# A change to a kernel

A Trainium2 kernel in raw Bass. Each change is traced through the code before it is run; then its result is given, and at the end why.

## The inputs

From the reference program:

~~~python
D_MODEL = 1024
BATCH = 1
SEQ = 512
DEPTH = 1
DEC_BATCH = 8
DEC_SEQ = 1
PAST_LEN = 4096
PAGE_SIZE = 128
D_A = D_MODEL
D_B = D_MODEL
N_MEM = 256
N_XHEADS = 4
D_XHEAD = D_MODEL // N_XHEADS
D_X = N_XHEADS * D_XHEAD
N_BRANCH = 3
K_A = 3
K_B = 31
D_FF = -(-8 * D_MODEL // (3 * 256)) * 256
SPLIT_SIZES = (D_A, D_A, D_A, D_B, D_B, D_X, N_BRANCH * D_MODEL)
D_IN = sum(SPLIT_SIZES)
EPS = 1e-6
kernel_name = "gated_branch_conv_xattn_decoder_step"
_drawn_inputs = setup_inputs
def setup_inputs(seed: int = 0) -> dict:
    key = jax.random.key(seed)
    ks = jax.random.split(key, 32)
    f32 = jnp.float32
    def nrm(k, shape, scale):
        return jax.random.normal(k, shape, f32) * scale
    def gain(k, shape):
        return 1.0 + 0.05 * jax.random.normal(k, shape, f32)
    L = DEPTH
    return {
        "x_prompt": nrm(ks[0], (BATCH, SEQ, D_MODEL), 1.0),
        "x_sample": nrm(ks[1], (DEC_BATCH, DEC_SEQ, D_MODEL), 1.0),
        "mem_prompt": nrm(ks[2], (BATCH, N_MEM, D_MODEL), 1.0),
        "cache_mem_k": nrm(ks[3], (L, DEC_BATCH, N_MEM, N_XHEADS, D_XHEAD), 1.0),
        "cache_mem_v": nrm(ks[4], (L, DEC_BATCH, N_MEM, N_XHEADS, D_XHEAD), 1.0),
        "state_conv_a": nrm(ks[5], (L, DEC_BATCH, K_A - 1, D_A), 1.0),
        "state_conv_b": nrm(ks[6], (L, DEC_BATCH, K_B - 1, D_B), 1.0),
        "norm_mix": gain(ks[7], (L, D_MODEL)),
        "w_in": nrm(ks[8], (L, D_MODEL, D_IN), D_MODEL ** -0.5),
        "b_gate": nrm(ks[9], (L, N_BRANCH * D_MODEL), 0.1),
        "conv_a_w": nrm(ks[10], (L, K_A, D_A), K_A ** -0.5),
        "w_out_a": nrm(ks[11], (L, D_A, D_MODEL), D_A ** -0.5),
        "conv_b_w": nrm(ks[12], (L, K_B, D_B), K_B ** -0.5),
        "conv_b_bias": nrm(ks[13], (L, D_B), 0.1),
        "ln_b_g": gain(ks[14], (L, D_B)),
        "ln_b_b": nrm(ks[15], (L, D_B), 0.1),
        "w_out_b": nrm(ks[16], (L, D_B, D_MODEL), D_B ** -0.5),
        "norm_mem": gain(ks[17], (L, D_MODEL)),
        "w_k": nrm(ks[18], (L, D_MODEL, N_XHEADS, D_XHEAD), D_MODEL ** -0.5),
        "w_v": nrm(ks[19], (L, D_MODEL, N_XHEADS, D_XHEAD), D_MODEL ** -0.5),
        "w_out_x": nrm(ks[20], (L, D_X, D_MODEL), D_X ** -0.5),
        "w_o": nrm(ks[21], (L, D_MODEL, D_MODEL), D_MODEL ** -0.5),
        "norm_ffn": gain(ks[22], (L, D_MODEL)),
        "w_ff_gate": nrm(ks[23], (L, D_MODEL, D_FF), D_MODEL ** -0.5),
        "w_ff_up": nrm(ks[24], (L, D_MODEL, D_FF), D_MODEL ** -0.5),
        "w_ff_down": nrm(ks[25], (L, D_FF, D_MODEL), D_FF ** -0.5),
        "norm_final": gain(ks[26], (D_MODEL,)),
    }
def setup_inputs(seed=0):
    import zlib
    import numpy as np
    out = dict(_drawn_inputs(seed))
    spreads = {}
    factors = {'ln_b_g': 3.178}
    for name, (base, spread) in spreads.items():
        noise = np.random.default_rng([zlib.crc32(name.encode()), seed]).standard_normal(out[name].shape)
        drawn = base * np.exp(spread * noise) if base else spread * noise
        out[name] = __import__('jax').numpy.asarray(drawn.astype(out[name].dtype))
    for name, factor in factors.items():
        out[name] = (out[name] * factor).astype(out[name].dtype)
    return out
~~~

## The kernel

This version passes the check below. Parts that the changes do not touch are left out, as marked.

~~~python
import itertools
from contextlib import ExitStack
import numpy as np
import concourse.bass as bass
from concourse import mybir
P = 128
D = 1024
KT = D // P
TP, TS = 512, 8
TOK = TP + TS
HALF = TOK // 2
N_MEM, NH, DH = 256, 4, 256
K_A, K_B = 3, 31
D_FF = 2816
FT = D_FF // P
CW = 256
HK = KT // 2
EPS = 1e-6
BATCHES = ((0, 2), (2, 4), (4, 7))
PAD = K_B - 1
SLOT = PAD + TOK
SG = 2 + TOK
MA = 16
WARM = 16
COL_AB, COL_AC, COL_AX, COL_BV, COL_BG, COL_Q, COL_GATE = (n * D for n in range(7))
BR_A, BR_B, BR_X = range(3)
(R_CB, R_MIX, R_BG, R_CA, R_CBIAS, R_LNG, R_LNB, R_FFN, R_MEM, R_ALL) = (
    0, 31, 32, 35, 38, 39, 40, 41, 42, 43)
PAR = R_MEM * KT
C_KV, C_B, C_Q, C_CX, C_X, C_BA, C_A, C_GB, C_OB, C_WO, C_F, C_D, C_END = (
    0, 8, 16, 20, 28, 36, 40, 48, 52, 56, 60, 82, 94)
C_DMA = C_B + 2
def number_uses():
    T, n = {}, 0
    def use(name, count=1):
        nonlocal n
        T[name] = n
        n += count
# ... lines 39 to 86 left out
def decoder_step(nc, x_prompt, x_sample, mem_prompt, cache_mem_k, cache_mem_v, state_conv_a,
# ... lines 88 to 92 left out
    ALU, ACT, AX = mybir.AluOpType, mybir.ActivationFunctionType, mybir.AxisListType
    T = number_uses()
    def chunks(w):
        return w.rearrange("(k p) n -> p k n", p=P)
# ... lines 97 to 100 left out
    wfg, wfu, wfd = (chunks(w[0]) for w in (w_ff_gate, w_ff_up, w_ff_down))
    kcache, vcache = (c[0].rearrange("s m h e -> (s m) (h e)").rearrange("(p a) c -> p a c", a=MA)
                      for c in (cache_mem_k, cache_mem_v))
    kout, vout = (o[0, 0].rearrange("m h e -> m (h e)").rearrange("(t p) c -> p t c", p=P)
# ... lines 105 to 108 left out
    sc_dram = nc.dram_tensor("sc_scratch", [NH, P, MA], f32).ap()
    p_dram = nc.dram_tensor("p_scratch", [NH, P, MA], f32).ap()
    SB_ROWS = TS * PAD // 2
    base = -(-nc.sbuf_base // 32) * 32
    used = {}
    def align(off):
        return -(-off // 32) * 32
    def at(name, shape, dt, off):
        size = 4 * int(np.prod(shape[1:]))
        used[name] = off + size
        return nc.alloc_sbuf_tensor_at(name, shape, dt, offset=base + off)
    CH_B = KT * CW * 4
    o_raw, o_wh, o_wl = 0, 2 * CH_B, 4 * CH_B
    o_bh = 6 * CH_B
    ACTV = KT * TOK
    BIG = 3 * ACTV
    o_bl = o_bh + 4 * BIG
    o_ub = o_bl + 4 * BIG
    o_mg = align(o_ub + 4 * (KT + 1) * SLOT)
    o_h = o_mg + 4 * ACTV
    o_sm = o_h + 4 * ACTV
    w_raw = at("w_raw", [P, 2, KT, CW], f32, o_raw)
    w_h = at("w_h", [P, 2, KT, CW], f32r, o_wh)
    w_l = at("w_l", [P, 2, KT, CW], f32r, o_wl)
    big_h = at("big_h", [P, BIG], f32r, o_bh)
    big_l = at("big_l", [P, BIG], f32r, o_bl)
    def part(big, n, words=ACTV, inner=TOK, skip=0):
        return big[:, n * ACTV + skip:n * ACTV + skip + words].rearrange("p (k t) -> p k t", t=inner)
    xn = [part(b, 0) for b in (big_h, big_l)]
    br = [part(b, 1) for b in (big_h, big_l)]
    zb = [part(b, 2) for b in (big_h, big_l)]
    mn = [part(b, 1, KT * N_MEM, N_MEM) for b in (big_h, big_l)]
    kT = [part(b, 2, KT * N_MEM, N_MEM) for b in (big_h, big_l)]
    vM = [part(b, 2, 2 * D, D, KT * N_MEM) for b in (big_h, big_l)]
    mid = [b[:, 0:FT * TOK].rearrange("p (k t) -> p k t", t=TOK) for b in (big_h, big_l)]
    mid_f = [b[:, 0:FT * TOK] for b in (big_h, big_l)]
    o_p2h, o_p2l = o_bh + 8 * ACTV, o_bl + 8 * ACTV
    x_st = at("x_st", [P, 4, D], f32, o_bh)
    xT = at("xT", [P, KT, TOK], f32, o_bl)
    nrm_2 = at("nrm_2", [P, KT, P], f32, o_p2h)
    xs_st = at("xs_st", [TS, D], f32, o_ub)
    hsum = at("hsum", [P, TOK], f32, o_p2l + 4 * D)
    tail = 4 * FT * TOK
    rms = at("rms", [P, TOK], f32, o_bh + tail)
    sgf = at("sgf", [P, 2, TOK], f32, o_bl + tail)
    ubyb = at("ubyb", [P, KT + 1, SLOT], f32, o_ub)
    merged = at("merged", [P, KT, TOK], f32, o_mg)
    yA = at("yA", [P, KT, TOK], f32, o_h)
    sgB = at("sgB", [P, KT, TOK], f32, o_h)
    h_sb = at("h_sb", [P, KT, TOK], f32, o_h)
    stage = [at(f"stage{n}", [P, D], f32, o_ub + 4 * D * n if n < 8 else o_h + 4 * D * (n - 6))
             for n in range(10)]
    par = at("par", [P, 3, P], f32, o_h)
    kv_f = at("kv_f", [P, 2, 2, CW], f32, o_h + 4 * D)
    gm_row = at("gm_row", [KT, P], f32, o_h + 8 * D)
    q_hl = [at(f"q_{n}", [P, 2, TOK], f32r, o_h + 8 * TOK * i) for i, n in enumerate("hl")]
    pt_hl = [at(f"pt_{n}", [P, 2, TP], f32r, o_h + 16 * TOK + 8 * TP * i) for i, n in enumerate("hl")]
    k_st = at("k_st", [P, MA, DH], f32, o_mg)
    v_st = [at("v_st0", [P, MA, DH], f32, o_mg), at("v_st1", [P, MA, DH], f32, o_p2h)]
    o_acc = at("o_acc", [P, 2, 2, DH], f32, o_p2l)
    ln_sum = at("ln_sum", [P, TOK], f32, o_p2l)
    uao = at("uao", [TS + 2, D], f32, o_p2h)
    hg = [at(f"hg_{n}", [P, KT, TOK], f32r, o_ub + 4 * ACTV * i) for i, n in enumerate("hl")]
    y_st = at("y_st", [P, 4, D], f32, o_ub)
    ys_st = at("ys_st", [TS, D], f32, o_ub + 16 * D)
    gfin = at("gfin", [P, D], f32, o_ub + 20 * D)
    junk = at("junk", [P, D], f32, o_ub + 24 * D)
    o = o_sm
    sg = at("sg", [P, 2, SG], f32, o)
    p_f = at("p_f", [P, 4, N_MEM], f32, o)
    nrm_t = at("nrm_t", [P, KT, P], f32, o)
    ubo = at("ubo", [PAD + TS, D], f32, o)
    o = align(o + 8 * SG)
    qrep = at("qrep", [P, 2, DH], f32, o)
    p32 = at("p32", [NH * TS, N_MEM], f32, o)
    o += 8 * DH
    ident = at("ident", [P, P], f32, o)
    o += 4 * P
    prm = at("prm", [P, R_ALL, KT], f32, o)
    o += 4 * KT * R_ALL
    ysb = at("ysb", [P, KT, TS], f32, o)
    o += 4 * KT * TS
    ysa = at("ysa", [P, KT, TS], f32, o)
    o += 4 * KT * TS
    ua_tail = at("ua_tail", [P, KT, TS + 2], f32, o)
    o += 4 * KT * (TS + 2)
    sc = at("sc", [P, NH, MA], f32, o)
    o += 256
    pT = at("pT", [P, NH, MA], f32, o)
    o += 256
    sel = at("sel", [P, TS], f32, o)
    o += 32
# ... lines 201 to 206 left out
    mx32, nb32, rsum32, rrec32 = (st[0:NH * TS, 32 + n:33 + n] for n in range(4))
    ssy, rfin, t_ = st[:, 36:51], st[:, 51:56], st[:, 56:64]
    assert base + o <= nc.sbuf_usable_end, (base + o, nc.sbuf_usable_end)
    junk_norm = at("junk_norm", [P, D], f32, o_bh + 4 * (ACTV + KT * N_MEM))
    def flat(t):
        return t[:, :, :].rearrange("p a b -> p (a b)")
    prm_f, ubyb_f, merged_f, yA_f = flat(prm), flat(ubyb), flat(merged), flat(yA)
    def param(tile, row):
        if isinstance(tile, int):
            return prm[:, row, tile:tile + 1]
        return prm_f[:, bass.ds(tile + row * KT, 1)]
    ctx = ExitStack()
    with ctx:
        acc = [ctx.enter_context(nc.psum_tensor(f"acc{n}", [P, 2, 512], f32)) for n in range(4)]
        def sem(name):
            return ctx.enter_context(nc.semaphore(name))
        acc_done = sem("acc_done")
        acc_read = sem("acc_read")
# ... lines 225 to 234 left out
        const_made = sem("const_made")
        ident_made = sem("ident_made")
        stats_clear = sem("stats_clear")
        table_loaded = sem("table_loaded")
        refined = sem("refined")
        sumsq = sem("sumsq")
        meansq = sem("meansq")
        rootsq = sem("rootsq")
        row_scaled = sem("row_scaled")
        nrm_hi = sem("nrm_hi")
        nrm_lo = sem("nrm_lo")
        kv_hi = sem("kv_hi")
        mv_hi = sem("mv_hi")
        kv_lo = sem("kv_lo")
        kv_stored = [sem("kv_stored0"), sem("kv_stored1")]
        state_sum = sem("state_sum")
        pads = sem("pads")
        b_sig = sem("b_sig")
        ubo_stored = sem("ubo_stored")
        q_hi = sem("q_hi")
        at_hi = sem("at_hi")
        at_exp = sem("at_exp")
        at_max = sem("at_max")
        at_step = sem("at_step")
        k_loaded = [sem("k_loaded0"), sem("k_loaded1")]
        v_loaded = [[sem(f"v_loaded{h}{n}") for n in range(2)] for h in range(2)]
        k_used = sem("k_used")
        sel_made = sem("sel_made")
        sc_out = sem("sc_out")
        sc_rows = sem("sc_rows")
        p_out = sem("p_out")
        p_cols = sem("p_cols")
        v_step = sem("v_step")
        ss_max = sem("ss_max")
        ss_exp = sem("ss_exp")
        ss_step = sem("ss_step")
        cv_step = sem("cv_step")
        cs_step = sem("cs_step")
        c_copied = sem("c_copied")
        u_used = sem("u_used")
        ca_step = sem("ca_step")
# ... lines 276 to 314 left out
        def halves(use):
            return acc[use % 4][:, :, 0:HALF]
        def turn(c):
            if isinstance(c, int):
                return (c - C_DMA) // 2 + 1
            i, per_pass, offset = c
            return i * (per_pass // 2) + ((offset - C_DMA) // 2 + 1)
        def ob(n):
            return T[f"ob{n // 2}"] + n % 2
        z_tmp = [ubyb[:, KT, 0:TOK], sg[:, 0, 0:TOK]]
        def two(ap):
            return ap.rearrange("p (h t) -> p h t", h=2)
        def f(ap):
            return ap.bitcast(f32)
        @block.sync
        def _(sp):
            def load(c, slot, src, col, k0=0, kn=KT):
                if isinstance(c, int) and c < C_DMA + 2:
                    if c >= 2:
                        sp.wait_ge(w_sub, 2 * c - 2)
                else:
                    sp.wait_ge(w_rest[slot], turn(c) * 16 - 16)
                sp.dma_start(w_raw[:, slot, 0:kn, :], src[:, k0:k0 + kn, bass.ds(col, CW)]) \
                    .then_inc(w_loaded[slot], 16)
            def rows(n, src):
                count = src.shape[0]
                sp.dma_start(stage[n][0:count, :], src).then_inc(row_in[n], 16)
            def x_rows(n):
                rows(2 + n, x_prompt[0, n * P:(n + 1) * P, :])
# ... lines 344 to 362 left out
            def pairs(c0, bodies, sources):
                with sp.Fori(0, bodies) as i:
                    for j in range(4):
                        src, col = sources[j % 2]
                        load((i, 4, c0 + j), j % 2, src, i * (2 * CW) + (col + (j // 2) * CW))
# ... lines 368 to 382 left out
            for j in range(4):
                load(C_WO + j, j % 2, wo, j * CW)
            sp.dma_start(conv_b_sample[0, :, 0:PAD - 1, :], state_conv_b[0, :, 1:PAD, :]).then_inc(stored, 16)
            sp.dma_start(conv_a_sample[0, :, 0:1, :], state_conv_a[0, :, 1:2, :]).then_inc(stored, 16)
            with sp.Fori(0, FT // 2) as i:
# ... lines 388 to 393 left out
            for s in range(2):
                sp.wait_ge(kv_stored[s], 16 * 4)
            sp.wait_ge(ubo_stored, 32)
            sp.wait_ge(uao_stored, 32)
            sp.wait_ge(y_out, 16 * 5)
        @block.gpsimd
        def _(pool):
# ... lines 401 to 409 left out
            nc.gpsimd.affine_select(out=sel[:, :], in_=sel[:, :], compare_op=ALU.is_ge, fill=0.0, base=0,
                                    pattern=[[-MA, TS]], channel_multiplier=1).then_inc(sel_made, 1)
            pool.wait_ge(sel_made, 2)
            nc.gpsimd.affine_select(out=sel[:, :], in_=sel[:, :], compare_op=ALU.is_ge, fill=0.0, base=MA - 1,
                                    pattern=[[MA, TS]], channel_multiplier=-1).then_inc(sel_made, 1)
            for c in range(C_DMA):
                if c >= 2:
# ... lines 417 to 428 left out
        def _(act):
            def done(use):
                act.wait_ge(acc_done, use + 1)
            def hi_part(slot):
                for s in range(2):
                    ks = slice(s * HK, (s + 1) * HK)
                    nc.scalar.activation(w_h[:, slot, ks, :], w_raw[:, slot, ks, :], ACT.Copy).then_inc(w_hi, 1)
            def negative(slot):
                nc.scalar.activation(w_l[:, slot, :, :], w_raw[:, slot, :, :], ACT.Copy, scale=-1.0).then_inc(w_neg, 1)
            def split(c, slot, last_use=None):
                act.wait_ge(w_loaded[slot], (c // 2 + 1) * 16)
                if c >= 2:
                    act.wait_ge(hi_used, c - 1)
                hi_part(slot)
                if c >= C_DMA:
                    done(last_use)
                    negative(slot)
            def split_in_loop(i, per_body, c0, j, last_use):
                act.wait_ge(w_loaded[j % 2], i * (8 * per_body) + 16 * ((c0 + j) // 2 + 1))
                act.wait_ge(hi_used, i * per_body + (c0 + j - 1))
                hi_part(j % 2)
                done(last_use)
                negative(j % 2)
            act.wait_ge(stats_clear, 1)
            nc.scalar.activation(rfin[:, 0:1], rfin[:, 0:1], ACT.Sqrt).then_inc(table_loaded, 1)
            act.dma_start(gm_row[:, :], norm_mem.rearrange("a (k p) -> (a k) p", p=P)).then_inc(gm_in, 16)
            def parameters(w, row, count, first=0):
                src = w.rearrange("r (t p) -> (r t) p", p=P)
                a = row * KT + first
                act.dma_start(par[a % P:a % P + count, a // P, :], src[first:first + count, :]).then_inc(prow_in, 16)
# ... lines 459 to 464 left out
            def squares(n, rows):
                act.wait_ge(row_in[n], 16)
                act.wait_ge(sumsq, n)
                nc.scalar.activation(junk_norm[0:rows, :], stage[n][0:rows, :], ACT.Square,
                                     accum_out=ss[0:rows, n:n + 1]).then_inc(sumsq, 1)
            def norm_tile(use, dst, cols, rows, src=nrm_t):
                act.wait_ge(acc_read, use + 1)
                nc.scalar.activation(dst[:, :, cols], src[:, :, 0:rows], ACT.Copy).then_inc(nrm_hi, 1)
# ... lines 473 to 481 left out
            def root(batch, a, b):
                act.wait_ge(meansq, batch + 1)
                nc.scalar.activation(rs_[:, a:b], ss[:, a:b], ACT.Sqrt).then_inc(rootsq, 1)
# ... lines 485 to 511 left out
            def load_k(h, u):
                act.dma_start(k_st[:, u * TS:(u + 1) * TS, :], kcache[:, u * TS:(u + 1) * TS, h * DH:(h + 1) * DH]) \
                    .then_inc(k_loaded[u], 16)
            act.wait_ge(state_sum, 3)
            for p in range(4):
                u0 = T["b"] + 4 * p
                split(C_B + 2 * p + 1, 1, u0 - 1)
                for j in range(2):
                    done(u0 + j)
                    act.wait_ge(acc_read, u0)
                    nc.scalar.activation(two(sg[:, j, 2:SG]), halves(u0 + j), ACT.Sigmoid).then_inc(b_sig, 1)
                split(C_B + 2 * p + 2, 0, u0 + 1)
                if p >= 2:
                    load_k(0, p - 2)
            def probs_t(h):
                use = T[f"pt{h}"]
                done(use)
                nc.scalar.activation(pt_hl[0][:, :, :], acc[use % 4][:, :, :], ACT.Copy).then_inc(at_hi, 1)
            def out_t(h):
                use = T[f"o{h}"]
                done(use)
                nc.scalar.activation(br[0][:, 2 * h:2 * h + 2, 0:TP], acc[use % 4][:, :, :], ACT.Copy) \
                    .then_inc(at_hi, 1)
            for s in range(2):
                act.wait_ge(kv_stored[s], 16 * 4)
            def q_part(h, j):
                use = T[f"q{h}{j}"]
                done(use)
                if h and j == 0:
                    done(T[f"s{h - 1}"])
                nc.scalar.activation(two(q_hl[0][:, j, :]), halves(use), ACT.Copy).then_inc(q_hi, 1)
            for h in range(NH):
                split(C_Q + h + 1, (h + 1) % 2, T["b"] + 15 if h == 0 else T[f"q{h - 1}1"])
                q_part(h, 0)
                if h:
                    probs_t(h - 1)
                q_part(h, 1)
                if h == 0:
                    act.wait_ge(acc_read, T["btail"] + 1)
                    act.dma_start(conv_b_prompt[0, 0], ubo[0:PAD, :]).then_inc(ubo_stored, 16)
                    act.dma_start(conv_b_sample[0, :, PAD - 1, :], ubo[PAD:PAD + TS, :]).then_inc(ubo_stored, 16)
                if h:
                    out_t(h - 1)
                    if h > 1:
                        act.wait_ge(k_used, 2 * h - 2)
                        load_k(h - 1, 1)
                    act.wait_ge(k_used, 2 * h - 1)
                    load_k(h, 0)
                use = T[f"s{h}"]
                done(use)
                if h == 0:
                    act.wait_ge(ubo_stored, 32)
                act.wait_ge(at_max, h + 1)
                for t in range(4):
                    nc.scalar.activation(p_f[:, t, :], acc[use % 4][:, t // 2, (t % 2) * N_MEM:(t % 2 + 1) * N_MEM],
                                         ACT.Exp, bias=nb[:, t:t + 1], scale=DH ** -0.5,
                                         accum_out=rsum[:, t:t + 1]).then_inc(at_exp, 1)
            def load_v(h):
                for n in range(2):
                    act.dma_start(v_st[h % 2][:, n * TS:(n + 1) * TS, :],
                                  vcache[:, n * TS:(n + 1) * TS, h * DH:(h + 1) * DH]).then_inc(v_loaded[h % 2][n], 16)
            def c_copy(n, use):
                done(use)
                nc.scalar.activation(two(sg[:, n, 2:SG]), halves(use), ACT.Copy).then_inc(c_copied, 1)
            def sample_out(h):
                use = T[f"so{h}"]
                done(use)
                nc.scalar.activation(br[0][:, 2 * h:2 * h + 2, TP:TOK],
                                     acc[use % 4][:, 0, 0:2 * TS].rearrange("p (e s) -> p e s", e=2),
                                     ACT.Copy).then_inc(v_hi, 1)
            split(C_CX + 1, 1, T["q31"])
            probs_t(3)
# ... lines 584 to 591 left out
            act.wait_ge(sc_out, 16)
            act.dma_start(p32[:, :], sc_dram.rearrange("h (s q) a -> (h s) (q a)", q=MA)).then_inc(sc_rows, 16)
            load_v(0)
            act.wait_ge(ss_max, 1)
            nc.scalar.activation(p32[:, :], p32[:, :], ACT.Exp, bias=nb32, scale=DH ** -0.5,
                                 accum_out=rsum32).then_inc(ss_exp, 1)
            act.wait_ge(ss_step, 3)
            act.dma_start(p_dram.rearrange("h (s q) a -> (h s) (q a)", q=MA), p32[:, :]).then_inc(p_out, 16)
            act.wait_ge(p_out, 16)
            act.dma_start(pT[:, :, :], p_dram.rearrange("h p a -> p h a")).then_inc(p_cols, 16)
            load_v(1)
            for q in range(2, 8):
# ... lines 604 to 610 left out
                if q in (4, 5):
                    act.wait_ge(v_step, MA * (q - 3))
                    load_v(q - 2)
            for h in (2, 3):
                sample_out(h)
            def gate_stage(t0, c0, row, sig):
                with act.Fori(0, 2) as i:
                    for p in range(2):
                        u0 = i * 8 + (t0 + 4 * p)
                        split_in_loop(i, 4, c0, 2 * p + 1, u0 - 1)
                        for j in range(2):
                            done(u0 + j)
                            act.wait_ge(acc_read, u0)
                            nc.scalar.activation(two(sg[:, j, 2:SG]), halves(t0 + 4 * p + j), ACT.Sigmoid,
                                                 bias=param(i * 4 + (2 * p + j), row)).then_inc(sig, 1)
                        split_in_loop(i, 4, c0, 2 * p + 2, u0 + 1)
# ... lines 627 to 637 left out
            def gate_b(n, use):
                if n == 2:
                    split(C_GB + n // 2 + 1, (n // 2 + 1) % 2, use - 1)
                done(use)
                if n == 0:
                    act.wait_ge(ba_lo, KT)
                nc.scalar.activation(two(sgB[:, n, :]), halves(use), ACT.Sigmoid,
                                     bias=param(n, R_BG + BR_B)).then_inc(gb_sig, 1)
            def ln_square(k):
                act.wait_ge(ln_sub, k + 1)
                if k >= 2:
                    act.wait_ge(ln_acc, k - 1)
                nc.scalar.activation(sg[:, k % 2, 0:TOK], ubyb[:, k, 0:TOK], ACT.Square).then_inc(ln_sq, 1)
            def z_sigmoid(k):
                act.wait_ge(z_aff, k + 1)
                if k >= 2:
                    act.wait_ge(z_f, k - 1)
                nc.scalar.activation(z_tmp[k % 2], ubyb[:, k, 0:TOK], ACT.Sigmoid, bias=param(k, R_LNB)) \
                    .then_inc(z_sig, 1)
            def z_hi_part(k):
                act.wait_ge(z_f, k + 1)
                if k == 0:
                    act.wait_ge(uao_stored, 32)
                nc.scalar.activation(zb[0][:, k, :], ubyb[:, k, 0:TOK], ACT.Copy).then_inc(z_hi, 1)
# ... lines 662 to 718 left out
            def split_next(i, j, last_use):
                split_in_loop(i, 2, C_F, j, last_use)
# ... lines 721 to 724 left out
            act.wait_ge(acc_read, T["d0"])
            act.dma_start(gfin[:, :], norm_final.rearrange("(a d) -> a d", a=1).broadcast_to([P, D])) \
                .then_inc(g_in, 16)
            for c in range(C_D + 1, C_END):
# ... lines 729 to 741 left out
            for part_n, (a, b, read) in enumerate(y_cols):
# ... lines 743 to 751 left out
                if part_n == 0:
                    nc.scalar.activation(t_[:, 0:1], t_[:, 1:2], ACT.Sqrt).then_inc(table_loaded, 1)
            act.wait_ge(y_step, 2)
            nc.scalar.activation(rfin[:, :], ssy[:, 0:5], ACT.Sqrt).then_inc(y_root, 1)
            for t in range(5):
                act.wait_ge(y_step, 3 + t)
# ... lines 758 to 762 left out
        def _(dve):
            V = nc.vector
            def done(use):
                dve.wait_ge(acc_done, use + 1)
            dve.wait_ge(stats_clear, 1)
            steps = 0
            def step(ins):
                nonlocal steps
                ins.then_inc(refined, 1)
                steps += 1
                dve.wait_ge(refined, steps)
            def refine(v, root, t, r):
                step(V.reciprocal(r, root))
                step(V.tensor_tensor(t, r, r, ALU.mult))
                step(V.tensor_tensor(t, t, v, ALU.mult))
                step(V.tensor_scalar(t, t, -0.5, 1.5, ALU.mult, ALU.add))
                step(V.tensor_tensor(r, r, t, ALU.mult))
            def norm_rows(batch, a, b):
                dve.wait_ge(sumsq, b)
                V.tensor_scalar(ss[:, a:b], ss[:, a:b], 1.0 / D, EPS, ALU.mult, ALU.add).then_inc(meansq, 1)
                dve.wait_ge(meansq, batch + 1)
                dve.wait_ge(rootsq, batch + 1)
                refine(ss[:, a:b], rs_[:, a:b], t_[:, a:b], rs_[:, a:b])
                for n in range(max(a, 2), b):
                    rows = TS if n == 6 else P
                    V.tensor_scalar(stage[n][0:rows, :], stage[n][0:rows, :], rs_[0:rows, n:n + 1], None,
                                    ALU.mult).then_inc(row_scaled, 1)
            def blocks(use, rows):
                return acc[use % 4][:, :, :].rearrange("p b (k r) -> p (b k) r", r=P)[:, :, 0:rows]
# ... lines 792 to 795 left out
            def norm_gain(use, gain_row, rows, buf):
                done(use)
                V.tensor_tensor(buf[:, :, 0:rows], blocks(use, rows),
                                prm[:, gain_row, :].rearrange("p (k r) -> p k r", r=1)
                                .broadcast_to([P, KT, rows]),
                                ALU.mult).then_inc(acc_read, 1)
            def norm_lo(dst, cols, rows, buf):
                nonlocal lo_count
                lo_count += 1
                dve.wait_ge(nrm_hi, lo_count)
                V.tensor_tensor(dst[1][:, :, cols], buf[:, :, 0:rows], f(dst[0][:, :, cols]),
                                ALU.subtract).then_inc(nrm_lo, 1)
# ... lines 808 to 818 left out
            def prep(c):
# ... lines 820 to 827 left out
                done(use)
                taps, row, samples = (PAD, R_CB, TS // 2) if c < 7 else (K_A - 1, R_CA, TS)
                prod = nrm_t[:, :, 0:samples * taps].rearrange("p k (s j) -> p k s j", j=taps)
                w = prm[:, row:row + taps, :].rearrange("p (s j) k -> p k s j", s=1) \
                    .broadcast_to([P, KT, samples, taps])
                if c > 5:
                    dve.wait_ge(state_sum, c - 5)
# ... lines 835 to 872 left out
            V.tensor_tensor(ysb[:, :, :], ysb[:, :, :],
                            prm[:, R_CBIAS, :].rearrange("p (k r) -> p k r", r=1).broadcast_to([P, KT, TS]), ALU.add).then_inc(state_sum, 1)
            V.memset(ubyb[:, 1:KT + 1, 0:PAD], 0.0).then_inc(pads, 1)
            def conv(tile, steps):
                y = ubyb_f[:, bass.ds(tile * SLOT, TP)]
                for k in steps:
                    if not isinstance(tile, int) or tile or k:
                        dve.wait_ge(cv_step, tile * K_B + min(k, K_B))
                    if k == K_B:
                        V.scalar_tensor_tensor(
                            ubyb_f[:, bass.ds(tile * SLOT + TP, TS)], ubyb_f[:, bass.ds(tile * SLOT + (SLOT + PAD + TP), TS)],
                            param(tile, R_CB + K_B - 1), flat(ysb)[:, bass.ds(tile * TS, TS)], ALU.mult, ALU.add) \
                            .then_inc(cs_step, 1)
                        continue
                    u = ubyb_f[:, bass.ds(tile * SLOT + (SLOT + k), TP)]
                    w = param(tile, R_CB + k)
                    if k == 0:
                        ins = V.tensor_scalar(y, u, w, param(tile, R_CBIAS), ALU.mult, ALU.add)
                    else:
                        ins = V.scalar_tensor_tensor(y, u, w, y, ALU.mult, ALU.add)
                    ins.then_inc(cv_step, 1)
            CV = K_B + 1
            Q4 = (range(0, 12), range(12, 16), range(16, 28), range(28, CV))
            dve.wait_ge(pads, 1)
            for i in range(2):
                for p in range(2):
# ... lines 899 to 908 left out
                    dve.wait_ge(b_sig, 4 * i + 2 * p + 2)
                    for j in range(2):
                        n = 4 * i + 2 * p + j
                        done(u0 + 2 + j)
                        V.tensor_tensor(two(ubyb[:, n + 1, PAD:SLOT]), halves(u0 + 2 + j), two(sg[:, j, 2:SG]),
                                        ALU.mult).then_inc(acc_read, 1 if j else 3)
            conv(1, range(29, K_B))
            dve.wait_ge(acc_read, T["b"] + 16)
            hi_count = 0
            def lo_part(use, dst, src, release=1):
                nonlocal hi_count
                hi_count += 1
                done(use)
                dve.wait_ge(at_hi, hi_count)
                ins = V.tensor_tensor(dst[1], src, f(dst[0]), ALU.subtract)
                if release:
                    ins.then_inc(acc_read, release)
            def q_lo(h, j):
                use = T[f"q{h}{j}"]
                done(use)
                dve.wait_ge(q_hi, 2 * h + j + 1)
                if h >= 2 and j == 0:
                    dve.wait_ge(k_used, 2 * h - 2)
                V.tensor_copy(qrep[:, h % 2, j * P:(j + 1) * P].rearrange("p (s a) -> p s a", a=MA),
                              acc[use % 4][:, 1, HALF - TS:HALF].rearrange("p (s a) -> p s a", a=1)
                              .broadcast_to([P, TS, MA]))
                V.tensor_tensor(two(q_hl[1][:, j, :]), halves(use), two(f(q_hl[0][:, j, :])),
                                ALU.subtract).then_inc(acc_read, 1)
            def probs_lo(h, release=1):
                use = T[f"pt{h}"]
                lo_part(use, [q[:, :, :] for q in pt_hl], acc[use % 4][:, :, :], release)
            def out_lo(h, release=1):
                use = T[f"o{h}"]
                lo_part(use, [b[:, 2 * h:2 * h + 2, 0:TP] for b in br], acc[use % 4][:, :, :], release)
            def query_rows(h):
                use = T[f"qr{h}"]
                done(use)
                V.tensor_copy(qrep[:, h % 2, :], acc[use % 4][:, 0, 0:DH]).then_inc(acc_read, 1)
            def sample_scores(h, u):
                dve.wait_ge(k_loaded[u], 16 * (h + 1))
                dve.wait_ge(acc_read, T[f"qr{h}"] + 1)
                for a in range(u * TS, (u + 1) * TS):
                    ins = V.scalar_tensor_tensor(k_st[:, a, :], k_st[:, a, :], 1.0, qrep[:, h % 2, :],
                                                 ALU.mult, ALU.mult, accum_out=sc[:, h, a:a + 1])
                ins.then_inc(k_used, 1)
            def score_max(h):
                use = T[f"s{h}"]
                done(use)
                scores = acc[use % 4][:, :, :].rearrange("p b (t m) -> p (b t) m", m=N_MEM)
                V.reduce_max(mx[:, :], scores, AX.X).then_inc(at_step, 1)
                dve.wait_ge(at_step, 2 * h + 1)
                V.tensor_scalar(nb[:, :], mx[:, :], -(DH ** -0.5), None, ALU.mult).then_inc(at_max, 1)
            def normalise(h, release):
                dve.wait_ge(at_exp, 4 * h + 4)
                V.reciprocal(rrec[:, :], rsum[:, :]).then_inc(at_step, 1)
                dve.wait_ge(at_step, 2 * h + 2)
                V.tensor_tensor(p_f[:, :, :], p_f[:, :, :],
                                rrec[:, :].rearrange("p (t m) -> p t m", m=1).broadcast_to([P, 4, N_MEM]),
                                ALU.mult).then_inc(acc_read, release)
            taps = (0, 14, 19, 24, 29)
            for h in range(NH):
                if h == 0:
                    conv(2, range(0, 3))
                q_lo(h, 0)
                if h:
                    probs_lo(h - 1)
                conv(2, range(taps[h], taps[h] + 3) if h else range(3, 8))
                q_lo(h, 1)
                if h == 0:
                    done(T["btail"])
                    V.tensor_copy(ubo[:, :].rearrange("p (b c) -> p b c", b=2),
                                  acc[T["btail"] % 4][0:PAD + TS, :, :]).then_inc(acc_read, 1)
                    conv(0, [K_B])
                    conv(1, [K_B])
                if h:
                    out_lo(h - 1)
                    sample_scores(h - 1, 0)
                query_rows(h)
                score_max(h)
                conv(2, range(taps[h] + 3, taps[h + 1]) if h else range(8, 11))
                normalise(h, 1)
                if h:
                    sample_scores(h - 1, 1)
                if h == 0:
                    conv(2, range(11, taps[1]))
            dve.wait_ge(c_copied, 1)
            probs_lo(3, 2)
            sample_scores(3, 0)
            dve.wait_ge(c_copied, 2)
            out_lo(3, 2)
            sample_scores(3, 1)
            V.memset(sg[:, :, 0:2], 0.0).then_inc(u_used, 1)
            conv(2, range(taps[NH], CV - 1))
            dve.wait_ge(sc_rows, 16)
            V.reduce_max(mx32, p32[:, :], AX.X).then_inc(ss_step, 1)
            dve.wait_ge(ss_step, 1)
            V.tensor_scalar(nb32, mx32, -(DH ** -0.5), None, ALU.mult).then_inc(ss_max, 1)
            conv(2, [K_B])
            dve.wait_ge(ss_exp, 1)
# ... lines 1008 to 1010 left out
            def sample_sum(h):
                dve.wait_ge(p_cols, 16)
                if h >= 2:
                    done(T[f"so{h - 2}"])
                for a in range(MA):
                    if a % TS == 0:
                        dve.wait_ge(v_loaded[h % 2][a // TS], 16 * (h // 2 + 1))
# ... lines 1018 to 1021 left out
                    else:
                        dve.wait_ge(v_step, MA * h + a - 1)
                        ins = V.scalar_tensor_tensor(o_, v, p, o_, ALU.mult, ALU.add)
                    ins.then_inc(v_step, 1)
            def sample_lo(h):
                use = T[f"so{h}"]
                done(use)
                dve.wait_ge(v_hi, h + 1)
                cols = slice(TP, TOK)
                V.tensor_tensor(br[1][:, 2 * h:2 * h + 2, cols],
                                acc[use % 4][:, 0, 0:2 * TS].rearrange("p (e s) -> p e s", e=2),
                                f(br[0][:, 2 * h:2 * h + 2, cols]), ALU.subtract).then_inc(acc_read, 1)
# ... lines 1034 to 1077 left out
            def ba_lo_part(n):
                dve.wait_ge(ba_hi, n + 1)
                V.tensor_tensor(br[1][:, n, :], yA[:, n, :], f(br[0][:, n, :]), ALU.subtract).then_inc(ba_lo, 1)
# ... lines 1081 to 1117 left out
            def gates_read(n):
                dve.wait_ge(gb_sig, n + 2)
                V.memset(mx[:, n // 2:n // 2 + 1], 0.0).then_inc(acc_read, 2)
# ... lines 1121 to 1137 left out
            def affine(k):
                V.scalar_tensor_tensor(ubyb[:, k, 0:TOK], ubyb[:, k, 0:TOK], param(k, R_LNG), sg[:, 1, 0:TOK],
                                       ALU.mult, ALU.mult).then_inc(z_aff, 1)
            def z_lo_part(k):
                dve.wait_ge(z_hi, k + 1)
                V.tensor_tensor(zb[1][:, k, :], ubyb[:, k, 0:TOK], f(zb[0][:, k, :]), ALU.subtract) \
                    .then_inc(z_lo, 1)
# ... lines 1145 to 1157 left out
            def m_lo_part(n):
                dve.wait_ge(m_hi, n + 1)
                V.tensor_tensor(br[1][:, n, :], merged[:, n, :], f(br[0][:, n, :]), ALU.subtract).then_inc(m_lo, 1)
            def x_copy(n):
                use = T[f"xt{n // 2}"] + n % 2
                done(use)
                V.tensor_copy(xT[:, n, 0:TP], acc[use % 4][:, 0, :])
                V.tensor_copy(xT[:, n, TP:TOK], acc[use % 4][:, 1, 0:TS]).then_inc(acc_read, 1)
# ... lines 1166 to 1178 left out
            def h_parts(n):
                dve.wait_ge(h_hi, n + 1)
                V.scalar_tensor_tensor(hg[1][:, n, :], h_sb[:, n, :], param(n, R_FFN), f(hg[0][:, n, :]),
                                       ALU.mult, ALU.subtract).then_inc(g_lo, 1)
                dve.wait_ge(h_sq, n + 1)
                if n == 0:
                    V.tensor_copy(hsum[:, :], sg[:, 0, 0:TOK]).then_inc(h_sum, 1)
                else:
                    dve.wait_ge(h_sum, n)
                    V.tensor_tensor(hsum[:, :], hsum[:, :], sg[:, n % 2, 0:TOK], ALU.add).then_inc(h_sum, 1)
# ... lines 1189 to 1226 left out
            def rows_out(p):
                for j in range(2):
                    use = T[f"y{p}"] + j
                    cols = slice((2 * p + j) * P, (2 * p + j + 1) * P)
                    done(use)
                    V.tensor_copy(y_st[:, :, cols], acc[use % 4][:, 0, :].rearrange("p (t c) -> p t c", c=P))
                    V.tensor_copy(ys_st[:, cols], acc[use % 4][0:TS, 1, 0:P]).then_inc(acc_read, 1)
# ... lines 1234 to 1241 left out
            dve.wait_ge(y_sq, 15)
            V.tensor_reduce(rfin[:, :], ssy.rearrange("p (c t) -> p t c", c=3), AX.X, ALU.add).then_inc(y_step, 1)
            dve.wait_ge(y_step, 1)
            V.tensor_scalar(ssy[:, 0:5], rfin[:, :], 1.0 / D, EPS, ALU.mult, ALU.add).then_inc(y_step, 1)
            dve.wait_ge(y_step, 2)
            dve.wait_ge(y_root, 1)
            refine(ssy[:, 0:5], rfin[:, :], ssy[:, 5:10], rfin[:, :])
            dve.wait_ge(g_in, 16)
            for t in range(5):
                rows = P if t < 4 else TS
                y = y_st[:, t, :] if t < 4 else ys_st[:, :]
                V.scalar_tensor_tensor(y, y, rfin[0:rows, t:t + 1], gfin[0:rows, :], ALU.mult, ALU.mult) \
                    .then_inc(y_step, 1)
        @block.tensor
        def _(pe):
            M = nc.tensor
            def free(use):
                if not isinstance(use, int) or use >= 4:
                    pe.wait_ge(acc_read, use - 3)
            def flip(out, src):
                rows = src.shape[0]
                return M.transpose(out, src, ident[0:rows, 0:rows])
            def flip8(use, src, rows):
                for k in range(KT):
                    last = flip(acc[use % 4][:, k // 4, (k % 4) * P:(k % 4) * P + rows], src[0:rows, k * P:(k + 1) * P])
                last.then_inc(acc_done, 1)
            def flip8_back(use, src, cols, count):
                for k in range(KT):
                    last = flip(acc[use % 4][0:count, k // 4, (k % 4) * P:(k % 4 + 1) * P], src(k)[:, cols])
                last.then_inc(acc_done, 1)
# ... lines 1272 to 1298 left out
            def tile(slot, j, use, x, c=None):
                last = tile_hi(slot, j, use, x, first_half=c if c is None else (lambda s: 2 * c + s + 1))
                if j:
                    last.then_inc(hi_used, 1)
                return tile_lo(slot, j, use, x, loaded=c)
            def chunk(c, slot, use, static, x, ready=None):
                def halves_of(s):
                    if isinstance(c, int):
                        return c * 2 + (s + 1)
                    return c[0] * (2 * c[1]) + (2 * c[2] + s + 1)
                for j in range(2):
                    free(use + j)
                    last = tile_hi(slot, j, static + j, x, ready=None if j else ready,
                            first_half=None if j else halves_of)
                last.then_inc(hi_used, 1)
                for j in range(2):
                    tile_lo(slot, j, static + j, x, loaded=None if j else c).then_inc(acc_done, 1)
# ... lines 1316 to 1323 left out
            def prep(c):
                use = T[f"prep{c}"]
                free(use)
                if c < 5:
                    pe.wait_ge(row_scaled, c + 1)
                else:
                    pe.wait_ge(row_in[c + 2], 16)
                flip8(use, stage[c + 2], (P, P, P, P, TS, SB_ROWS, SB_ROWS, 2 * TS)[c])
# ... lines 1332 to 1372 left out
            def pairs(t0, c0, xs, ready=None):
                with pe.Fori(0, 2) as i:
                    for j in range(4):
                        if j == 1 and ready is not None:
                            pe.wait_ge(*ready)
                        chunk((i, 4, c0 + j), j % 2, i * 8 + (t0 + 2 * j), t0 + 2 * j, xs[j % 2])
            for j in range(8):
                chunk(C_B + j, j % 2, T["b"] + 2 * j, T["b"] + 2 * j, xn)
            def q_tile(h, j):
                use = T[f"q{h}{j}"]
                free(use)
                tile(h % 2, j, use, xn, c=None if j else C_Q + h).then_inc(acc_done, 1)
            def probs_t(h):
                use = T[f"pt{h}"]
                free(use)
                pe.wait_ge(acc_read, T[f"s{h}"] + 1)
                for t in range(4):
                    for m in range(2):
                        last = flip(acc[use % 4][:, m, t * P:(t + 1) * P], p_f[:, t, m * P:(m + 1) * P])
                last.then_inc(acc_done, 1)
            def query_rows(h):
                use = T[f"qr{h}"]
                free(use)
                pe.wait_ge(acc_read, T[f"q{h}1"] + 1)
                for j in range(2):
                    last = M.matmul(acc[use % 4][:, 0, j * P:(j + 1) * P],
                                    qrep[:, h % 2, j * P:(j + 1) * P], ident[:, :], start=True, stop=True)
                last.then_inc(acc_done, 1)
            def out_t(h):
                use = T[f"o{h}"]
                free(use)
                if h == 0:
                    pe.wait_ge(kv_lo, 4)
                pe.wait_ge(acc_read, T[f"pt{h}"] + 1)
                for e in range(2):
                    for m in range(2):
                        cols = slice(h * DH + e * P, h * DH + (e + 1) * P)
                        for n, (v, p) in enumerate(((0, 0), (0, 1), (1, 0))):
                            last = M.matmul(acc[use % 4][:, e, :], vM[v][:, m, cols], pt_hl[p][:, m, :],
                                            start=m == 0 and n == 0, stop=m == 1 and n == 2)
                last.then_inc(acc_done, 1)
            for h in range(NH):
                q_tile(h, 0)
                if h:
                    probs_t(h - 1)
                q_tile(h, 1)
                if h == 0:
                    use = T["btail"]
                    free(use)
                    pe.wait_ge(acc_read, T["b"] + 16)
                    flip8_back(use, lambda k: ubyb[:, k + 1, :], slice(SLOT - TS - PAD, SLOT), PAD + TS)
                if h:
                    out_t(h - 1)
                query_rows(h)
                use = T[f"s{h}"]
                free(use)
                for t in range(4):
                    for e in range(2):
                        for n, (q, k) in enumerate(((0, 0), (0, 1), (1, 0))):
                            last = M.matmul(acc[use % 4][:, t // 2, (t % 2) * N_MEM:(t % 2 + 1) * N_MEM],
                                            q_hl[q][:, e, t * P:(t + 1) * P], kT[k][:, 2 * h + e, :],
                                            start=e == 0 and n == 0, stop=e == 1 and n == 2)
                last.then_inc(acc_done, 1)
            free(T["c0"])
            tile(0, 0, T["c0"], xn, c=C_CX).then_inc(acc_done, 1)
            probs_t(3)
            free(T["c1"])
            tile(0, 1, T["c1"], xn).then_inc(acc_done, 1)
            out_t(3)
            def sample_out(h):
                use = T[f"so{h}"]
                free(use)
                pe.wait_ge(v_step, MA * (h + 1))
                for e in range(2):
                    for n in range(2):
                        last = M.matmul(acc[use % 4][:, 0, e * TS:(e + 1) * TS], o_acc[:, h % 2, n, e * P:(e + 1) * P],
                                        sel[:, :], start=n == 0, stop=n == 1)
                last.then_inc(acc_done, 1)
# ... lines 1451 to 1464 left out
            def mean(use, src):
                free(use)
                for b in range(2):
                    last = M.matmul(acc[use % 4][:, b, 0:HALF], ones[:, 0:1].broadcast_to([P, P]),
                                    src[:, b * HALF:(b + 1) * HALF], start=True, stop=True)
                last.then_inc(acc_done, 1)
# ... lines 1471 to 1499 left out
            def rows_out(p):
                for j in range(2):
                    use, n = T[f"y{p}"] + j, 2 * p + j
                    free(use)
                    pe.wait_ge(acc_read, T[f"d{p}"] + j + 1)
                    for t in range(4):
                        flip(acc[use % 4][:, 0, t * P:(t + 1) * P], h_sb[:, n, t * P:(t + 1) * P])
                    flip(acc[use % 4][0:TS, 1, 0:P], h_sb[:, n, TP:TOK]).then_inc(acc_done, 1)
# ... lines 1508 to 1514 left out
                    def halves_of(s, c=c):
                        return 2 * c + s + 1
# ... lines 1517 to 1532 left out
_INS = ["x_prompt", "x_sample", "mem_prompt", "cache_mem_k", "cache_mem_v", "state_conv_a",
# ... lines 1534 to 1536 left out
_OUTS = [(1, TP, D), (TS, 1, D), (1, 1, N_MEM, NH, DH), (1, 1, N_MEM, NH, DH), (1, 1, K_A - 1, D),
         (1, 1, K_B - 1, D), (1, TS, K_A - 1, D), (1, TS, K_B - 1, D)]
def kernel(**inputs):
# ... lines 1540 to 1545 left out
    for name in _INS:
        a = _np.ascontiguousarray(inputs[name])
        arrays[f"in_{name}_dram"] = a
        args.append(nc.dram_tensor(f"in_{name}_dram", a.shape, _mybir.dt.from_np(a.dtype), kind="ExternalInput").ap())
    for i, shape in enumerate(_OUTS):
        args.append(nc.dram_tensor(f"out_{i}_dram", shape, _mybir.dt.float32, kind="ExternalOutput").ap())
# ... lines 1552 to 1555 left out
~~~

## The check

Each version is built for the chip and then run in the instruction-level simulator with its race detector on. The run must end, and the outputs must be finite and agree with the reference within bounds. A version can fail by a data race, a semaphore race, a deadlock, NaN or inf, wrong values, a read of memory that it has not written, or a refusal by the build. The simulator fills memory that was never written with NaN and refuses most reads of bytes that still belong to an earlier tile. The race detector takes semaphore waits and drains, with what follows from them, as order. Queue order serves between TensorE's matmuls and transposes, except in the row-tile case below; on another engine it does not order a compute instruction's write after an earlier compute instruction's read, whatever the distance. It also counts as data races, when nothing orders them, two engines on one PSUM bank and 32-partition quadrant, reads included; two matmuls from different row tiles of one tiling mode into one bank and quadrant; and two Pool instructions in which different Q7 cores both read or both write the same 16 partitions, the cores being counted from each operand's start partition. A wait on an engine's compute instruction covers its earlier compute instructions. Most reads of SBUF or PSUM bytes last written under another tensor's name are refused, padding included.

## Change 1, to the kernel above

~~~diff
--- before.py
+++ after.py
@@ -142,6 +142,7 @@
     vM = [part(b, 2, 2 * D, D, KT * N_MEM) for b in (big_h, big_l)]
     mid = [b[:, 0:FT * TOK].rearrange("p (k t) -> p k t", t=TOK) for b in (big_h, big_l)]
     mid_f = [b[:, 0:FT * TOK] for b in (big_h, big_l)]
+    ubo = at("ubo", [PAD + TS, D], f32, o_bh + 4 * (ACTV + 6 * TOK))
     o_p2h, o_p2l = o_bh + 8 * ACTV, o_bl + 8 * ACTV
     x_st = at("x_st", [P, 4, D], f32, o_bh)
     xT = at("xT", [P, KT, TOK], f32, o_bl)
@@ -177,7 +178,6 @@
     sg = at("sg", [P, 2, SG], f32, o)
     p_f = at("p_f", [P, 4, N_MEM], f32, o)
     nrm_t = at("nrm_t", [P, KT, P], f32, o)
-    ubo = at("ubo", [PAD + TS, D], f32, o)
     o = align(o + 8 * SG)
     qrep = at("qrep", [P, 2, DH], f32, o)
     p32 = at("p32", [NH * TS, N_MEM], f32, o)
@@ -252,6 +252,7 @@
         b_sig = sem("b_sig")
         ubo_stored = sem("ubo_stored")
         q_hi = sem("q_hi")
+        q_rep = sem("q_rep")
         at_hi = sem("at_hi")
         at_exp = sem("at_exp")
         at_max = sem("at_max")
@@ -530,6 +531,8 @@
             def out_t(h):
                 use = T[f"o{h}"]
                 done(use)
+                if h == 3:
+                    act.wait_ge(ubo_stored, 32)
                 nc.scalar.activation(br[0][:, 2 * h:2 * h + 2, 0:TP], acc[use % 4][:, :, :], ACT.Copy) \
                     .then_inc(at_hi, 1)
             for s in range(2):
@@ -550,6 +553,7 @@
                     act.wait_ge(acc_read, T["btail"] + 1)
                     act.dma_start(conv_b_prompt[0, 0], ubo[0:PAD, :]).then_inc(ubo_stored, 16)
                     act.dma_start(conv_b_sample[0, :, PAD - 1, :], ubo[PAD:PAD + TS, :]).then_inc(ubo_stored, 16)
+                    nc.scalar.activation(rfin[:, 1:2], rfin[:, 1:2], ACT.Exp).then_inc(table_loaded, 1)
                 if h:
                     out_t(h - 1)
                     if h > 1:
@@ -559,8 +563,6 @@
                     load_k(h, 0)
                 use = T[f"s{h}"]
                 done(use)
-                if h == 0:
-                    act.wait_ge(ubo_stored, 32)
                 act.wait_ge(at_max, h + 1)
                 for t in range(4):
                     nc.scalar.activation(p_f[:, t, :], acc[use % 4][:, t // 2, (t % 2) * N_MEM:(t % 2 + 1) * N_MEM],
@@ -926,12 +928,12 @@
             def q_lo(h, j):
                 use = T[f"q{h}{j}"]
                 done(use)
-                dve.wait_ge(q_hi, 2 * h + j + 1)
                 if h >= 2 and j == 0:
                     dve.wait_ge(k_used, 2 * h - 2)
                 V.tensor_copy(qrep[:, h % 2, j * P:(j + 1) * P].rearrange("p (s a) -> p s a", a=MA),
                               acc[use % 4][:, 1, HALF - TS:HALF].rearrange("p (s a) -> p s a", a=1)
-                              .broadcast_to([P, TS, MA]))
+                              .broadcast_to([P, TS, MA])).then_inc(q_rep, 1)
+                dve.wait_ge(q_hi, 2 * h + j + 1)
                 V.tensor_tensor(two(q_hl[1][:, j, :]), halves(use), two(f(q_hl[0][:, j, :])),
                                 ALU.subtract).then_inc(acc_read, 1)
             def probs_lo(h, release=1):
@@ -981,10 +983,10 @@
                     conv(0, [K_B])
                     conv(1, [K_B])
                 if h:
+                    sample_scores(h - 1, 0)
                     out_lo(h - 1)
-                    sample_scores(h - 1, 0)
+                score_max(h)
                 query_rows(h)
-                score_max(h)
                 conv(2, range(taps[h] + 3, taps[h + 1]) if h else range(8, 11))
                 normalise(h, 1)
                 if h:
@@ -1393,7 +1395,7 @@
             def query_rows(h):
                 use = T[f"qr{h}"]
                 free(use)
-                pe.wait_ge(acc_read, T[f"q{h}1"] + 1)
+                pe.wait_ge(q_rep, 2 * h + 2)
                 for j in range(2):
                     last = M.matmul(acc[use % 4][:, 0, j * P:(j + 1) * P],
                                     qrep[:, h % 2, j * P:(j + 1) * P], ident[:, :], start=True, stop=True)
@@ -1426,6 +1428,7 @@
                 query_rows(h)
                 use = T[f"s{h}"]
                 free(use)
+                pe.wait_ge(acc_read, T[f"q{h}1"] + 1)
                 for t in range(4):
                     for e in range(2):
                         for n, (q, k) in enumerate(((0, 0), (0, 1), (1, 0))):
~~~

### Trace

1. Hunks.
- `ubo` moves to `o_bh + 4 * (ACTV + 6 * TOK)` inside `big_h`; the old copy at `o_sm` goes.
- New semaphore `q_rep`.
- ScalarE `out_t(3)` waits `ubo_stored >= 32`.
- New Exp on `rfin[:, 1:2]`, incrementing `table_loaded`.
- The `ubo_stored` wait before the first Exp into `p_f` is removed.
- VectorE `q_lo`: the `q_hi` wait moves below the `qrep` copy, which now increments `q_rep`.
- VectorE order: `sample_scores(h-1, 0)` before `out_lo`, `score_max` before `query_rows`.
- TensorE `query_rows` waits `q_rep >= 2h+2`; the `acc_read` wait on `q{h}1` moves before the score matmuls.

2. The moved `q_hi` wait. Do ScalarE and VectorE now share a PSUM bank at once? Trip h=0, j=0, use `q00`, tensor `acc[use % 4]` of shape [128, 2, 512] fp32, so index b is one 2 KiB bank.
- ScalarE `q_part(0, 0)`: `done(use)`, then `activation(two(q_hl[0][:, j, :]), halves(use), ACT.Copy).then_inc(q_hi, 1)`. `halves` is `[:, :, 0:260]`: both banks, 128 partitions.
- VectorE `q_lo(0, 0)`: `done(use)`, then `tensor_copy` from `acc[use % 4][:, 1, 252:260]`: bank 1, 128 partitions.
- Before the change `dve.wait_ge(q_hi, 1)` stood ahead of that copy and put it after the ScalarE read. Now it stands after it.

3. Does another wait order the pair? VectorE's earlier waits in this trip are `cv_step` inside `conv(2, range(0, 3))`, its own, and `acc_read >= T["b"] + 16`, also its own increments. `acc_done >= use+1` comes from TensorE, which finished `q00` before either reader could begin, so it carries nothing from `q_part(0, 0)`. In the other direction ScalarE never waits on `q_rep`; its waits are `split`'s (`w_loaded`, `hi_used`, `done(T["b"]+15)`) and `done(q00)`. The same one increment releases both readers. The Trainium skill, page "PSUM — Partial Sum Buffer", states that two different engines on one bank and quadrant collide, a ScalarE read with a VectorE read included, and the check counts this as a data race.

4. Other trips. h=0, j=1: VectorE has seen `q_hi >= 1` only; ScalarE's read of `q01` is increment 2. h=2, j=0: the added `k_used >= 2` is VectorE's own counter; needed is `q_hi >= 5`, seen 4. h=3, j=1: `probs_lo(2)` waited `at_hi` for `probs_t(2)`, which precedes `q_part(3, 1)` on ScalarE, so increment 8 stays uncovered. All eight (h, j) pairs leave the two reads of bank 1 unordered.

5. New `ubo` place. ACTV = 4160; offset 4160 + 3120 = 7280 words, 1024 words long, to 8304, on partitions 0..37. `br[0]` tiles 6 and 7 span 7280..8320, so `kT` at 8320 is untouched. `mn` ends at 6208 and `junk_norm` spans 6208..7232, both below. VectorE writes `ubo` under its name after `done(T["btail"])`; the DMAs wait `acc_read >= T["btail"] + 1`. The next writer, `out_t(3)`, is held by `ubo_stored >= 32`, and `sample_out(3)` follows it on ScalarE behind that wait. Earlier users of these bytes in omitted lines cannot be traced.

6. Removed wait before Exp into `p_f`. It guarded the `ubo` stores at `o_sm`, now gone. `sg` shares those bytes; its last VectorE read increments `acc_read` to `T["b"] + 16`, and ScalarE still waits `acc_read >= T["btail"] + 1` earlier in trip 0, a later count.

7. New Exp on `rfin[:, 1:2]`. ScalarE waited `stats_clear` at its start; the clearing line is left out. The later VectorE write of `rfin` follows `y_sq >= 15`, a later ScalarE event by name; that increment and any wait on `table_loaded` are not printed. Exp of the 1.0 set there is finite.

8. Counting order on `acc_read`. TensorE order is `qr{h}` then `s{h}`; VectorE increments once in `query_rows(h)` and once in `normalise(h)`, still in that order, since `score_max` adds nothing. Can `score_max(h)` deadlock waiting for `s{h}`? TensorE needs `acc_read >= q{h}1 + 1`, given by `q_lo(h, 1)` earlier, and `free(s{h})` needs uses up to `s{h}-4`, which in the printed order precede `q{h}1`; `number_uses` is left out. `q_rep` reaches 2h+2 at `q_lo(h, 1)`, so both `qrep` halves are written before the matmuls. `sample_scores(h-1, 0)` needs `k_loaded[0]`, issued in ScalarE trip h-1 after `k_used >= 2h-3`, met in VectorE trip h-1. No cycle shows in these lines.

9. Weighing. The unordered ScalarE and VectorE reads of bank 1 at `q00` are present on every schedule and come at the first trip of the attention loop, ahead of anything in steps 5 to 8, where no printed fault was found. The forecast is a data race on PSUM between `q_part(0, 0)` and the `qrep` copy.

Verdict before the run: it fails with a data race (chance of passing: 4 in 100).

### Result

The version failed with a data race.

~~~text
PsumBankConflict: PSUM bank conflict (core 0): Activation READ(acc0) and the earlier DVE READ(acc0) both use PSUM bank 1, partitions 0-31, and nothing orders them: the earlier instruction is DVE instruction #147 and engine Activation is only synchronized with DVE instructions through #140.
Prior Instruction I-1903 : DVE TensorCopy wait:S[acc_done]>=41 out=[dt.float32@qrep_99_set:[[512, 128], [1, 128]]] in=[dt.float32@acc0_set+764:[[1024, 128], [1, 8], [0, 16]]]  update:S[q_rep]++1
Current Instruction I-755 : ACT Activation wait:S[acc_done]>=41 out=[dt.float32r@q_h_80_set:[[1040, 128], [1, 520]]] in=[dt.float32@acc0_set:[[1024, 128], [512, 2], [1, 260]], 0, 1, 0] func=ActivationFunctionType.Copy  update:S[q_hi]++1
~~~

## Trying a fix

Steps 2 to 4 found this fault. The DVE TensorCopy I-1903 is the `qrep` copy of `q_lo(0, 0)`; Activation I-755 is `q_part(0, 0)`. Both waits are `acc_done>=41`, and both read bank 1 of `acc0`. The moved `q_hi` wait must again precede the copy, which mends all eight calls.

~~~diff
--- before.py
+++ after.py
@@ -929,4 +929,5 @@
                 use = T[f"q{h}{j}"]
                 done(use)
+                dve.wait_ge(q_hi, 2 * h + j + 1)
                 if h >= 2 and j == 0:
                     dve.wait_ge(k_used, 2 * h - 2)
@@ -934,5 +935,4 @@
                               acc[use % 4][:, 1, HALF - TS:HALF].rearrange("p (s a) -> p s a", a=1)
                               .broadcast_to([P, TS, MA])).then_inc(q_rep, 1)
-                dve.wait_ge(q_hi, 2 * h + j + 1)
                 V.tensor_tensor(two(q_hl[1][:, j, :]), halves(use), two(f(q_hl[0][:, j, :])),
                                 ALU.subtract).then_inc(acc_read, 1)
~~~

Each `qrep` copy now follows ScalarE's read of the same accumulator, and the subtraction follows on VectorE. `q_rep` still counts two per head, and `q_part` waits on nothing that this copy supplies, so no cycle appears. The early `query_rows`, the moved score wait and the reordered VectorE calls stay. What could still be hidden is an omitted user of the bytes now holding `ubo`, or of `table_loaded`; the printed ranges and waits make that unlikely. Chance of passing: 88 in 100.

The patched version passed the check.

The run confirms that the restored `q_hi` wait orders the two reads and that no second fault shows in the simulator; the patched version was not run on a chip. The patch cures the fault. It gives up one part of the change, the `qrep` copy ahead of ScalarE's read. A ScalarE wait on `q_rep` in `q_part` would also order them; no run tested that, or any hunk alone.

## Why change 1 failed

The check's rule decides: two engines on one PSUM bank and quadrant need an order, reads included. Before the change, `dve.wait_ge(q_hi, 2 * h + j + 1)` ahead of the copy supplied it. The Trainium skill, page "PSUM — Partial Sum Buffer", says that overlapping ScalarE and VectorE reads there raise a collision error and mostly return wrong data, so a run on the chip can be harmed when the two reads of bank 1 overlap in time.

The trace in hindsight. The forecast before the first run was right; steps 2 and 3 decided it. Step 8 is false for h=1 in "issued in ScalarE trip h-1 after `k_used >= 2h-3`": `load_k(0, 0)` is issued in the earlier `p` loop at p=2, with no `k_used` wait; the statement holds for h=2 and 3. Steps 5, 7 and 8 rested partly on left-out lines (earlier users of the `ubo` bytes, the clearing of `rfin`, `number_uses`). The patched version keeps those changes and passes, which settles these doubts for the simulator only. Step 3 is loose in placing the `acc_read >= T["b"] + 16` wait in this trip: it stands before the `for h in range(NH)` loop, which leaves the argument unchanged. The `k_used >= 2` that step 4 calls added is not from the change: that wait stands in the kernel before it, and the argument is again unchanged.

To carry over. When a wait is moved below an instruction that reads or writes PSUM, check whether it was the only order against another engine's access to the same bank and quadrant; two engines that read there after the same TensorE increment still need an order between them.
